# A change to a kernel

A Trainium2 kernel in raw Bass. Each change is traced through the code before it is run; then its result is given, and at the end why.

## The inputs

From the reference program:

~~~python
D_MODEL = 1024
BATCH = 1
SEQ = 256
DEPTH = 2
HEAD_DIM = 64
N_HEADS = 16
D_MIX = N_HEADS * HEAD_DIM
N_HEADS_A = 8
N_KV_A = 2
WINDOW = 128
N_HEADS_B = 4
MOBA_BLOCK = 256
MOBA_TOPK = 3
N_HEADS_C = 4
C_KV_LATENT = 128
N_IDX_HEADS = 4
IDX_DIM = 64
DSA_TOPK = 256
D_FF = 2816
N_BUCKETS = 32
MAX_DISTANCE = 128
RMS_EPS = 1e-6
Q_BLOCK = 128
A_Q = N_HEADS_A * HEAD_DIM
A_KV = N_KV_A * HEAD_DIM
B_QKV = N_HEADS_B * HEAD_DIM
C_Q = N_HEADS_C * HEAD_DIM
C_QIDX = N_IDX_HEADS * IDX_DIM
COL_SIZES = (A_Q, A_KV, A_KV, B_QKV, B_QKV, B_QKV, C_Q, C_KV_LATENT, C_QIDX, IDX_DIM, N_IDX_HEADS)
D_IN = A_Q + 2 * A_KV + 3 * B_QKV + C_Q + C_KV_LATENT + C_QIDX + IDX_DIM + N_IDX_HEADS
N_MIXERS = 2
N_CONV_LAYERS = (DEPTH + 1) // 2
N_ATTN_LAYERS = DEPTH // 2
CONV_WIDTH = 31
HEAD_DIM_2 = D_MODEL // N_HEADS
D_ATTN = N_HEADS * HEAD_DIM_2
BLOCK_Q = 128
LN_EPS = 1e-5
_first_inputs = second_inputs
_narrow_inputs = second_inputs
ATTN_WIDTH = N_HEADS * HEAD_DIM
def setup_inputs(seed=0):
    out = dict(first_inputs(seed))
    for name, value in second_inputs(seed + 1).items():
        if name != "x":
            out[name + "_2"] = value
    for name, value in third_inputs(seed + 2).items():
        if name != "x":
            out[name + "_3"] = value
    return out
def setup_inputs(seed=0):
    import zlib
    import numpy as np
    out = dict(_drawn_inputs(seed))
    spreads = {}
    factors = {'l0_attn_norm_3': 8.0,
     'l0_w_in_3': 3.757,
     'l0_cmp_pe_k_3': 8.0,
     'l0_cmp_w1_k_3': 8.0,
     'l0_cmp_w2_k_3': 8.0,
     'l0_cmp_pe_v_3': 64.0,
     'l0_cmp_w1_v_3': 8.0,
     'l0_cmp_w2_v_3': 7.749,
     'l0_w_out_3': 3.55,
     'l0_ffn_norm_3': 8.0,
     'l0_peer_wq_3': 8.0,
     'l0_peer_keys_3': 8.0,
     'l0_peer_u_3': 8.0,
     'l0_peer_v_3': 8.0,
     'l1_attn_norm_3': 8.0,
     'l1_w_in_3': 3.092,
     'l1_f_bias_3': 64.0,
     'l1_w_out_3': 3.064,
     'l1_ffn_norm_3': 22.883,
     'l1_peer_wq_3': 8.0,
     'l1_peer_keys_3': 8.0,
     'l1_peer_u_3': 8.0,
     'l1_peer_v_3': 8.0,
     'final_norm_3': 7.846}
    for name, (base, spread) in spreads.items():
        noise = np.random.default_rng([zlib.crc32(name.encode()), seed]).standard_normal(out[name].shape)
        drawn = base * np.exp(spread * noise) if base else spread * noise
        out[name] = __import__('jax').numpy.asarray(drawn.astype(out[name].dtype))
    for name, factor in factors.items():
        out[name] = (out[name] * factor).astype(out[name].dtype)
    return out
~~~

## The kernel

This version passes the check below. Parts that the changes do not touch are left out, as marked.

~~~python
import math
from contextlib import ExitStack
import numpy as np
import concourse.bass as bass
from concourse import mybir
F32 = mybir.dt.float32
F32R = mybir.dt.float32r
U32 = mybir.dt.uint32
ALU = mybir.AluOpType
ACT = mybir.ActivationFunctionType
AX_X = mybir.AxisListType.X
P = 128
T = 256
TT = T // P
D = 1024
DC = D // P
HD = 64
NH = 16
NP = NH // 2
FF = 2816
FC = FF // P
SLAB = 2048
# ... lines 23 to 31 left out
NKEYS = 128
# ... lines 33 to 35 left out
QUARTER = NKEYS // 4
LAG = QUARTER // 2
ROUNDS = NKEYS // 2
BATCH = 8
# ... lines 40 to 81 left out
CONST_AT = {}
# ... lines 83 to 98 left out
VEC_W = _at
# ... lines 100 to 106 stand in the diff
        self.step, self.count, self.start = step, 0, 0
    def up(self):
        self.count += self.step
        return self.sem
    def at(self, n):
        return self.start + n * self.step
class Views:
    pass
class Machine:
# ... lines 116 to 140 stand in the diff
        self.rounded, self.slab_done = signal("slab_rounded"), signal("slab_done")
        self.rest_dve, self.rest_pool = signal("slab_rest_dve"), signal("slab_rest_pool")
        self.x_done = signal("x_done")
        self.squared, self.squares_added = signal("squared"), signal("squares_added")
        self.summed, self.meaned, self.rooted = signal("squares_summed"), signal("mean_ready"), signal("root_ready")
        self.scaled, self.h_rounded, self.h_ready = signal("scaled"), signal("h_rounded"), signal("h_ready")
# ... lines 147 to 152 stand in the diff
        self.collected_act, self.collected_dve = signal("collected_act"), signal("collected_dve")
        self.table_filled, self.lines_made, self.lines_copied = signal("table_filled"), signal("lines_made"), signal("lines_copied")
        self.bias_turned, self.bias_copied = signal("bias_turned"), signal("bias_copied")
# ... lines 156 to 181 left out
        self.rest_at, counts = [], {True: 0, False: 0}
        for name, j in plan:
# ... lines 184 to 193 stand in the diff
        return self.x_done, self.x_done.start - 3 + j
    def const(self, name):
        at, width, rows = CONST_AT[name]
        return self.consts[0:rows, at:at + width]
    def vec(self, name, k=0, n=1):
        at = VEC_AT[name][0]
        return self.vectors[:, at + k:at + k + n]
    def carve(self, *dims, dt=None):
# ... lines 202 to 208 stand in the diff
            return view
        return view.rearrange(f"p ({' '.join(names)}) -> p {' '.join(names)}", **dict(zip(names, dims)))
    def width(self, m):
# ... lines 212 to 215 left out
def attention_order(n_items, stages):
    for tick in range(n_items + 7):
        for stage in reversed(range(8)):
            if stage in stages and 0 <= tick - stage < n_items:
# ... lines 220 to 226 stand in the diff
    return v
def norm_views(k, v):
    v.square, v.rstd = k.carve(DC, T), k.carve(T)
def attention_views(k, v):
    v.probs, v.probs_t, v.stats = k.carve(5, 2, T), k.carve(3, 2, T), k.carve(6, 16)
# ... lines 232 to 246 stand in the diff
    v.bias = k.carve(NH, T)
# ... lines 248 to 258 left out
    k.taken = mark
# ... lines 260 to 263 left out
        for pair in range(NP):
# ... lines 265 to 289 left out
    k.taken = mark
# ... lines 291 to 311 left out
    k.taken = 3 * DC * T
    v.h = k.carve(DC, T)
    norm_views(k, v)
    k.taken = 0
# ... lines 316 to 321 left out
    k.taken = 3 * DC * T
# ... lines 323 to 326 left out
    k.taken = 0
    qkv_views(k, v)
    k.taken = mark
# ... lines 330 to 334 left out
        for pair in range(NP):
# ... lines 336 to 361 left out
    k.taken = mark
# ... lines 363 to 371 left out
    k.taken = mark
# ... lines 373 to 388 left out
    v.hidden = k.carve(LAG, 2, T)
# ... lines 390 to 393 left out
    k.taken = mark
    v.keys, v.chosen, v.s = k.carve(2 * PH, P), k.carve(TT, 3, NSEL), k.carve(PH, 4, P)
    v.q, v.cand, v.at = k.carve(2, T), k.carve(2, TT, 256), k.carve(2, TT, TOPK, dt=U32)
    v.best, v.found, v.index = k.carve(2, 4, TOPK), k.carve(2, 4, TOPK, dt=U32), k.carve(2, 4, TOPK)
    v.part, v.ranks = k.carve(4, TOPK, dt=U32), k.carve(4, TOPK)
    v.hot = k.firsts[:, 0:4 * TOPK * TOPK].rearrange("p (j n) -> p j n", n=TOPK)
    v.small = k.carve(TT, 3, PH)
    v.tops = [v.chosen[:, i, 2, :].rearrange("p (h j) -> p h j", h=PH) for i in range(TT)]
    k.taken = mark
    v.gate_map = k.carve(QUARTER, T)
    v.firsts = k.firsts.rearrange("p (b n) -> p b n", n=P)
    v.seconds = k.seconds.rearrange("p (b a n) -> p b a n", a=2, n=QUARTER)
    v.matches = k.carve(2, BATCH, QUARTER)
    v.seq = [("query", j) for j in range(PH)] + [("up", r) for r in range(LAG)]
    for r in range(ROUNDS):
        v.seq += [("down", r)] + [("up", r + LAG)] * (r + LAG < ROUNDS)
    v.up_at = [v.seq.index(("up", r)) for r in range(ROUNDS)]
    v.down_at = [v.seq.index(("down", r)) for r in range(ROUNDS)]
# ... lines 412 to 416 left out
class TensorE:
    def __init__(self, k):
        self.k, self.slab = k, 0
    def take(self):
        k = self.k
        n = self.slab
# ... lines 423 to 429 stand in the diff
        nc.tensor.matmul(out, lhs[0], rhs[1], start=False, stop=False, **options)
        return nc.tensor.matmul(out, lhs[1], rhs[0], start=False, stop=last, **options)
    def stage_enters(self, consts):
        k = self.k
        ready, value = k.x_ready(0)
# ... lines 435 to 450 stand in the diff
        width = by_token or T
        w = [part[:, 0:DC * width].rearrange("p (k n) -> p k n", k=DC) for part in (high, low)]
        for half in range(2):
            for c in range(DC):
# ... lines 455 to 457 left out
                cols = slice(half * P, (half + 1) * P)
# ... lines 459 to 464 left out
    def out_project(self, first_chunk):
        k, nc = self.k, self.k.nc
        for j in range(DC // 2):
# ... lines 468 to 472 left out
            for half in range(2):
                for c in range(DC):
                    if j == 0 and half == 0:
                        nc.tensor.wait_ge(k.h_ready.sem, k.h_ready.at(first_chunk + c + 1))
                    cols = slice(half * P, (half + 1) * P)
                    mm = self.product(bank[:, half * T:(half + 1) * T], [part[:, c, cols] for part in w],
                                      (k.h[:, c, 0, :], k.h[:, c, 1, :]), c == 0, c == DC - 1)
            mm.then_inc(k.slab_done.up())
    def down(self, hidden_at, hidden_values, first, last):
        k, nc = self.k, self.k.nc
        high, low = self.take()
        for e in range(2):
            nc.tensor.wait_ge(k.hidden_ready.sem, k.hidden_ready.at(hidden_values[e]))
            hidden = k.hidden[:, hidden_at + e, 0, :], k.hidden[:, hidden_at + e, 1, :]
            for c in range(DC):
                cols = slice(e * D + c * P, e * D + (c + 1) * P)
# ... lines 489 to 528 stand in the diff
        for j in range(NH // 2):
# ... lines 530 to 537 left out
        for stage, n in attention_order(len(v.items), (SCORES, TURN, VALUES)):
# ... lines 539 to 569 left out
    def mixer_one(self, v, l):
# ... lines 571 to 578 stand in the diff
            self.project_slab(n, k.banks[n % 3], by_token)
            if n == 1:
                nc.tensor.wait_ge(k.small.sem, k.small.at(3))
# ... lines 582 to 610 left out
        self.out_project(DC)
# ... lines 612 to 618 stand in the diff
            self.project_slab(c, k.banks[c % 3])
        nc.tensor.wait_ge(k.padded.sem, k.padded.at(1))
        n_act = n_pool = 0
        for m in range(CONV_ON_PE * TAPS):
            c, tap = DC - CONV_ON_PE + m // TAPS, m % TAPS
            bank = k.banks[4 + c % 2]
# ... lines 625 to 652 left out
            self.project_slab(n, k.banks[n % 3], by_token)
# ... lines 654 to 660 stand in the diff
            for n in range(NP):
                hd = part * NP + n
                rows = slice(HD * (hd % 2), HD * (hd % 2) + HD)
                bank = k.banks[n % 2]
# ... lines 665 to 669 left out
            for n in range(NP):
                bank = k.banks[2 + n % 2]
                nc.tensor.wait_ge(k.masked.sem, k.masked.at(part * NP + n + 1))
# ... lines 673 to 678 left out
            for pair in range(NP // 2):
                bank = k.banks[4 + pair % 2]
# ... lines 681 to 693 left out
            nc.tensor.wait_ge(k.collected_act.sem, k.collected_act.at((part + 1) * NP // 2))
        self.out_project(DC)
# ... lines 696 to 702 stand in the diff
            mm = nc.tensor.matmul(k.banks[6][0:NH, 0:T], v.w_f[:, n, :], v.h[:, n, :], start=(n == 0), stop=(n == DC - 1))
# ... lines 704 to 707 left out
        self.out_project(DC)
# ... lines 709 to 715 stand in the diff
                nc.tensor.wait_ge(k.evacuated.sem, k.evacuated.at(n - 2))
            self.project_slab(n, k.banks[n % 3], by_token)
            if kind == "rope":
# ... lines 719 to 721 left out
                nc.tensor.matmul(k.banks[3 + turns % 2], k.const("rot"), v.raws[:, turns % 2], start=True, stop=True).then_inc(k.rotated.up())
                turns += 1
        nc.tensor.wait_ge(k.small.sem, k.small.at(4))
# ... lines 725 to 782 left out
        self.out_project(DC)
# ... lines 784 to 790 stand in the diff
# ... lines 791 to 813 left out
        bank = k.banks[6 + hd % 2]
# ... lines 815 to 826 left out
        high, low = self.take()
        bank = k.banks[4 + r % 2]
# ... lines 829 to 838 left out
        bank = k.banks[6 + b % 2]
# ... lines 840 to 851 left out
class ScalarE:
    def __init__(self, k):
        self.k, self.slab = k, 0
    def round_slab(self):
        k, nc = self.k, self.k.nc
        m = self.slab
        if m == len(k.plan):
            return
        self.slab += 1
        width = k.width(m)
        nc.scalar.wait_ge(k.arrived[m % RING].sem, 16 * (m // RING + 1))
        if m >= PARTS:
            nc.scalar.wait_ge(k.slab_done.sem, m - PARTS + 1)
        nc.scalar.activation(k.high[m % PARTS][:, 0:width], k.slabs[m % RING][:, 0:width], ACT.Copy).then_inc(k.rounded.up())
    def stage_enters(self, consts):
        k = self.k
        ready, value = k.x_ready(0)
# ... lines 869 to 874 left out
    def norm(self, v):
        k, nc = self.k, self.k.nc
        for j in range(DC // 2):
            ready, value = k.x_ready(j)
            nc.scalar.wait_ge(ready.sem, value)
            nc.scalar.activation(v.square[:, 2 * j:2 * j + 2, :], k.x[:, 2 * j:2 * j + 2, :], ACT.Square).then_inc(k.squared.up())
        self.root(v.rstd)
    def root(self, rstd):
        k, nc = self.k, self.k.nc
        nc.scalar.wait_ge(k.meaned.sem, k.meaned.at(1))
        nc.scalar.activation(rstd, rstd, ACT.Sqrt).then_inc(k.rooted.up())
# ... lines 886 to 898 left out
    def evacuate(self, n, dst, bank):
        k, nc = self.k, self.k.nc
        nc.scalar.wait_ge(k.slab_done.sem, k.slab_done.at(n + 1))
        nc.scalar.activation(dst, bank, ACT.Copy).then_inc(k.evacuated.up())
    def projected(self, n, by_token):
        return self.k.banks[n % 3].rearrange("p (a t) -> p a t", a=2)[:, :, 0:by_token or T]
    def ffn(self, v, gain, first):
        k, nc = self.k, self.k.nc
        self.stage_enters(False)
        if k.slab_done.start:
            nc.scalar.wait_ge(k.slab_done.sem, k.slab_done.start)
        for c in range(DC):
            ready, value = k.x_ready(c // 2)
            nc.scalar.wait_ge(ready.sem, value)
# ... lines 913 to 934 stand in the diff
            it = v.items[n]
            keys = P * (it["tile"] + 1)
            small = v.stats[:, n % 6, :]
# ... lines 938 to 953 left out
                nc.scalar.activation(v.o[:, it["pair"], it["tile"] * P:(it["tile"] + 1) * P], k.banks[6 + n % 2][:, 0:P],
                                     ACT.Copy).then_inc(k.collected_act.up())
# ... lines 956 to 1028 left out
        for part in range(2):
# ... lines 1030 to 1069 left out
        for n, (kind, dst, by_token) in enumerate(v.jobs):
# ... lines 1071 to 1174 left out
        high = k.banks[6 + b % 2].rearrange("p (t a n) -> p a n t", t=BATCH, a=2)[:, 0]
        nc.scalar.activation(v.gate_map[:, :, t0:t0 + BATCH], high, ACT.Copy).then_inc(k.halfway.up())
    def separate(self, v, r):
# ... lines 1178 to 1181 left out
        at = 2 * (r % 2)
        nc.scalar.activation(k.hidden[:, at:at + 2, 0, :], v.hidden[:, r % LAG], ACT.Copy).then_inc(k.hidden_rounded.up())
class VectorE:
    def __init__(self, k):
        self.k, self.slab = k, 0
    def rest_slab(self):
        k, nc = self.k, self.k.nc
        m = self.slab
        if m == len(k.plan):
            return
        self.slab += 1
        if rest_on_pool(*k.plan[m]):
# ... lines 1194 to 1200 stand in the diff
        instruction.then_inc(k.dve_step.up())
        k.nc.vector.wait_ge(k.dve_step.sem, k.dve_step.count)
    def stage_enters(self, consts):
        k = self.k
        ready, value = k.x_ready(0)
        k.nc.vector.wait_ge(ready.sem, value)
        if consts:
            k.nc.vector.wait_ge(k.move.sem, 16)
    def inverse_root(self, rstd, sums, summed, n):
        k, nc = self.k, self.k.nc
        nc.vector.wait_ge(k.summed.sem, k.summed.at(summed))
        nc.vector.tensor_scalar(rstd, sums, 1.0 / n, EPS, ALU.mult, ALU.add).then_inc(k.meaned.up())
        nc.vector.wait_ge(k.rooted.sem, k.rooted.at(1))
        self.then(nc.vector.reciprocal(rstd, rstd))
# ... lines 1215 to 1227 stand in the diff
        for c in range(DC):
            self.h_rest(c, v.h[:, c, :])
    def h_rest(self, c, src, first=0):
        k, nc = self.k, self.k.nc
        nc.vector.wait_ge(k.h_rounded.sem, k.h_rounded.at(first + c + 1))
        nc.vector.tensor_tensor(k.h[:, c, 1, :], src, k.h[:, c, 0, :], ALU.subtract).then_inc(k.h_ready.up())
    def out_project(self, v, base, bias=None):
        k, nc = self.k, self.k.nc
        for j in range(DC // 2):
            self.rest_slab()
            both = k.x[:, 2 * j:2 * j + 2, :]
            bank = k.banks[j % 2].rearrange("p (a t) -> p a t", a=2)
# ... lines 1240 to 1243 left out
            for a in range(2):
                x = k.x[:, 2 * j + a, :]
                add = nc.vector.scalar_tensor_tensor(out=x, in0=bank[:, a, :], scalar=k.vec(bias, 2 * j + a), in1=x, op0=ALU.add, op1=ALU.add)
# ... lines 1247 to 1250 left out
    def add_down(self, scale, slabs):
        k, nc = self.k, self.k.nc
        nc.vector.wait_ge(k.slab_done.sem, k.slab_done.at(slabs))
        for j in range(DC // 2):
            both = k.x[:, 2 * j:2 * j + 2, :]
            nc.vector.scalar_tensor_tensor(out=both, in0=k.banks[j].rearrange("p (a t) -> p a t", a=2), scalar=scale, in1=both,
                                           op0=ALU.mult, op1=ALU.add).then_inc(k.x_done.up())
    def ffn(self, v, gain, first):
        k, nc = self.k, self.k.nc
        self.stage_enters(False)
        for c in range(DC):
# ... lines 1262 to 1296 stand in the diff
            nc.vector.wait_ge(k.bias_turned.sem, k.bias_turned.at(j + 1))
            nc.vector.tensor_copy(v.bias[:, 2 * j:2 * j + 2, :], k.banks[4 + j % 3].rearrange("p (a t) -> p a t", a=2)).then_inc(k.bias_copied.up())
    def attention(self, v):
        k, nc = self.k, self.k.nc
        for stage, n in attention_order(len(v.items), (SHIFT, NORMALISE, COLLECT)):
            it = v.items[n]
            keys = P * (it["tile"] + 1)
            p, small = v.probs[:, n % 5, :, 0:keys], v.stats[:, n % 6, :]
# ... lines 1305 to 1330 left out
                        mul = nc.vector.tensor_scalar(row, row, small[:, 8 + e:9 + e], it["gate"][:, e:e + 1], ALU.mult, ALU.mult)
# ... lines 1332 to 1335 left out
                dst = v.o[:, it["pair"], it["tile"] * P:(it["tile"] + 1) * P]
                nc.vector.wait_ge(k.valued.sem, k.valued.at(n + 1))
                if it["add"] >= 0:
                    nc.vector.wait_ge(k.collected_dve.sem, k.collected_dve.at(it["add"] + 1))
# ... lines 1340 to 1451 left out
        for part in range(2):
# ... lines 1453 to 1482 left out
        self.then(nc.vector.scalar_tensor_tensor(out=v.f, in0=v.f, scalar=0.0, in1=v.soft, op0=ALU.min, op1=ALU.subtract))
        at = CONST_AT["ones"][0]
# ... lines 1485 to 1491 left out
    def nsa(self, v):
# ... lines 1493 to 1497 left out
        for n, (kind, dst, _) in enumerate(v.jobs):
# ... lines 1499 to 1532 left out
        for i in range(TT):
# ... lines 1534 to 1536 left out
            for e in range(2):
                bias = nc.vector.scalar_tensor_tensor(
# ... lines 1539 to 1663 left out
        at = slice(b % 2 * BATCH, b % 2 * BATCH + BATCH)
# ... lines 1665 to 1667 left out
        cols = iota[:, quarter * QUARTER:(quarter + 1) * QUARTER].unsqueeze(1).to_broadcast([P, BATCH, QUARTER])
# ... lines 1669 to 1684 left out
        at = v.gate_map[:, :, t0:t0 + BATCH]
        low = k.banks[6 + b % 2].rearrange("p (t a n) -> p a n t", t=BATCH, a=2)[:, 1]
# ... lines 1687 to 1693 left out
        at = 2 * r % QUARTER
        nc.vector.tensor_tensor(v.hidden[:, r % LAG], v.gate_map[:, at:at + 2, :], v.hidden[:, r % LAG], ALU.mult).then_inc(k.multiplied.up())
    def separate(self, v, r):
        k, nc = self.k, self.k.nc
        at = 2 * (r % 2)
        nc.vector.wait_ge(k.hidden_rounded.sem, k.hidden_rounded.at(r + 1))
        nc.vector.tensor_tensor(k.hidden[:, at:at + 2, 1, :], v.hidden[:, r % LAG], k.hidden[:, at:at + 2, 0, :], ALU.subtract).then_inc(k.hidden_ready.up())
class GpSimd:
    def __init__(self, k):
        self.k, self.slab = k, 0
    def rest_slabs(self, end):
        k, nc = self.k, self.k.nc
        while self.slab < min(end, len(k.plan)):
            m = self.slab
            self.slab += 1
# ... lines 1709 to 1715 stand in the diff
        ready, value = k.x_ready(0)
        k.nc.gpsimd.wait_ge(ready.sem, value)
        if consts:
            k.nc.gpsimd.wait_ge(k.move.sem, 16)
    def ffn(self, v, first):
        k, nc = self.k, self.k.nc
        self.stage_enters(False)
        for j in range(DC // 2):
            nc.gpsimd.wait_ge(k.squared.sem, k.squared.at(j + 1))
            pair = v.square[:, 2 * j:2 * j + 2, :]
            if j == 1:
                nc.gpsimd.tensor_tensor(v.squares, v.square[:, 0:2, :], pair, ALU.add).then_inc(k.squares_added.up())
# ... lines 1728 to 1772 left out
        for n, (kind, dst, _) in enumerate(v.jobs):
# ... lines 1774 to 1800 left out
class SyncE:
    def __init__(self, k):
        self.k = k
    def load_slabs(self):
# ... lines 1805 to 1812 stand in the diff
        nc.sync.wait_ge(k.x_done.sem, k.x_done.count)
        nc.sync.dma_start(k.out, k.x).then_inc(k.stored.up(), 16)
        nc.sync.wait_ge(k.stored.sem, k.stored.count)
def program(nc, dram, out, ctx, stages):
    k = Machine(nc, dram, out, ctx, plan_of(stages))
    pe, act, dve, pool, sp = TensorE(k), ScalarE(k), VectorE(k), GpSimd(k), SyncE(k)
    k.bias_views = bias_lines_views(k)
    nc.scalar.dma_start(k.x, dram["x"]).then_inc(k.small.up(), 16)
    nc.scalar.dma_start(k.vectors, dram["vectors"]).then_inc(k.small.up(), 16)
    nc.gpsimd.dma_start(k.consts, dram["consts"]).then_inc(k.move.up(), 16)
    sp.load_slabs()
# ... lines 1824 to 1831 stand in the diff
            pe.ffn(v, first)
            act.ffn(v, args[0], first)
            dve.ffn(v, args[0], first)
# ... lines 1835 to 1875 left out
def plan_of(stages):
# ... lines 1877 to 1884 stand in the diff
            plan += [(f"keys_up{l}", r) for r in range(LAG)]
            for r in range(ROUNDS):
                plan += [(f"keys_down{l}", r)] + [(f"keys_up{l}", r + LAG)] * (r + LAG < ROUNDS)
# ... lines 1888 to 1909 left out
    k, cols = w.shape
# ... lines 1911 to 1923 left out
    for name, (at, width, rows) in CONST_AT.items():
# ... lines 1925 to 1956 left out
        up = i["w_kv_up_c"][l]
# ... lines 1958 to 1994 left out
def build(nc, arrays, stages):
    dram = {n: nc.dram_tensor(f"in_{n}", v.shape, F32, kind="ExternalInput").ap() for n, v in arrays.items()}
    out = nc.dram_tensor("out_x", [P, DC, T], F32, kind="ExternalOutput").ap()
    scratch = nc.dram_tensor("bias_lines", [NH, 384], F32)
    dram["bias_lines"] = scratch.ap()
    dram["bias_skew"] = bass.AP(scratch, 0, [[1, P], [384, NH], [1, T]])
    dram["bias_rows"] = nc.dram_tensor("bias_rows", [P, NH, T], F32).ap()
# ... lines 2002 to 2012 left out
~~~

## The check

Each version is built for the chip and then run in the instruction-level simulator with its race detector on. The run must end, and the outputs must be finite and agree with the reference within bounds. A version can fail by a data race, a semaphore race, a deadlock, NaN or inf, wrong values, a read of memory that it has not written, or a refusal by the build. The simulator fills memory that was never written with NaN and refuses most reads of bytes that still belong to an earlier tile. The race detector takes semaphore waits and drains, with what follows from them, as order. Queue order serves between TensorE's matmuls and transposes, except in the row-tile case below; on another engine it does not order a compute instruction's write after an earlier compute instruction's read, whatever the distance. It also counts as data races, when nothing orders them, two engines on one PSUM bank and 32-partition quadrant, reads included; two matmuls from different row tiles of one tiling mode into one bank and quadrant; and two Pool instructions in which different Q7 cores both read or both write the same 16 partitions, the cores being counted from each operand's start partition. A wait on an engine's compute instruction covers its earlier compute instructions. Most reads of SBUF or PSUM bytes last written under another tensor's name are refused, padding included.

## Change 1, to the kernel above

~~~diff
--- before.py
+++ after.py
@@ -100,7 +100,7 @@
 RING = 4
 PARTS = 3
 AHEAD = 2
-ROOM = 18400
+HIDDEN_W = FC * 2 * T
 class Signal:
     def __init__(self, ctx, nc, name, step=1):
         self.sem = ctx.enter_context(nc.semaphore(name))
@@ -116,25 +116,35 @@
     def __init__(self, nc, dram, out, ctx, plan):
         self.nc, self.dram, self.out, self.plan = nc, dram, out, plan
         self.signals = []
-        def sbuf(name, width, dt=F32):
-            return ctx.enter_context(nc.sbuf_tensor(name, [P, width], dt))[:, :]
+        at = -(-nc.sbuf_base // 64) * 64
+        end = nc.sbuf_usable_end // 64 * 64
+        def sbuf(name, width, dt=F32, alias=None):
+            nonlocal at
+            place = at if alias is None else alias
+            if alias is None:
+                at += -(-4 * width // 64) * 64
+            assert place + 4 * width <= end, (name, place, width)
+            return nc.alloc_sbuf_tensor_at(name, [P, width], dt, offset=place)[:, :]
         def signal(name, step=1):
             self.signals.append(Signal(ctx, nc, name, step))
             return self.signals[-1]
         psum = ctx.enter_context(nc.psum_tensor("psum", [P, 8 * BANK], F32))
         self.banks = [psum[:, i * BANK:(i + 1) * BANK] for i in range(8)]
         self.bank_pairs = [psum[:, 2 * i * BANK:2 * (i + 1) * BANK].rearrange("p (e k) -> p e k", e=2) for i in range(4)]
+        places = [at + 4 * SLAB * i for i in range(RING)]
         self.slabs = [sbuf(f"slab{i}", SLAB) for i in range(RING)]
+        self.low = [sbuf(f"slab_low{i}", SLAB, F32R, place) for i, place in enumerate(places)]
         self.high = [sbuf(f"slab_high{i}", SLAB, F32R) for i in range(PARTS)]
-        self.low = [sbuf(f"slab_low{i}", SLAB, F32R) for i in range(PARTS)]
         self.x = sbuf("x", DC * T).rearrange("p (c t) -> p c t", t=T)
         self.h = sbuf("h_parts", DC * 2 * T, F32R).rearrange("p (c a t) -> p c a t", a=2, t=T)
-        self.hidden = sbuf("hidden_parts", 4 * 2 * T, F32R).rearrange("p (c a t) -> p c a t", a=2, t=T)
-        self.firsts = sbuf("firsts", 2 * BATCH * P, F32R)
-        self.seconds = sbuf("seconds", 2 * BATCH * 2 * QUARTER, F32R)
         self.consts = sbuf("consts", CONST_W)
         self.vectors = sbuf("vectors", VEC_W)
-        self.room = sbuf("room", ROOM)
+        self.room_words = (end - at) // 64 * 16
+        room_end = at + 4 * self.room_words
+        self.room = sbuf("room", self.room_words)
+        self.hidden = sbuf("hidden_parts", HIDDEN_W, F32R, room_end - 4 * HIDDEN_W).rearrange("p (c a t) -> p c a t", a=2, t=T)
+        self.firsts = sbuf("firsts", 2 * BATCH * P, F32R, room_end - 4 * 2 * BATCH * P)
+        self.seconds = sbuf("seconds", 2 * BATCH * 2 * QUARTER, F32R, room_end - 4 * (2 * BATCH * P + 2 * BATCH * 2 * QUARTER))
         self.taken = 0
         self.arrived = [signal(f"slab_arrived{i}", 16) for i in range(RING)]
         self.small, self.move, self.stored = signal("small_load", 16), signal("pool_move", 16), signal("stored", 16)
@@ -147,6 +157,7 @@
         self.evacuated = signal("evacuated")
         self.dve_step, self.act_step, self.pool_step, self.pe_step = (signal(f"{e}_step") for e in ("dve", "act", "pool", "pe"))
         self.up_scaled, self.gated, self.multiplied = signal("up_scaled"), signal("gated"), signal("multiplied")
+        self.up_copied, self.up_added, self.pair_done = signal("up_copied"), signal("up_added"), signal("pair_done")
         self.hidden_rounded, self.hidden_ready = signal("hidden_rounded"), signal("hidden_ready")
         self.scored, self.biased, self.shifted, self.exped = (signal(n) for n in ("scored", "biased", "shifted", "exped"))
         self.normed, self.turned, self.settled, self.valued = (signal(n) for n in ("normed", "turned", "settled", "valued"))
@@ -184,10 +195,12 @@
             on_pool = rest_on_pool(name, j)
             counts[on_pool] += 1
             self.rest_at.append((self.rest_pool if on_pool else self.rest_dve, counts[on_pool]))
-    def begin(self):
+    def begin(self, stage, before):
         for signal in self.signals:
             signal.start = signal.count
         self.taken = 0
+        self.first_pair = 0 if before in ("ffn", None) else 1
+        self.sum_bank = self.banks[1 if before == "ffn" and stage != "ffn" else 7]
     def x_ready(self, j):
         if self.x_done.start == 0:
             return self.small, 32
@@ -202,7 +215,7 @@
         width = math.prod(dims)
         view = self.room[:, self.taken:self.taken + width]
         self.taken += width
-        assert self.taken <= ROOM, self.taken
+        assert self.taken <= self.room_words, self.taken
         view = view if dt is None else view.bitcast(dt)
         names = "abcd"[:len(dims)]
         if len(dims) == 1:
@@ -220,7 +233,7 @@
                 yield stage, tick - stage
 SCORES, SHIFT, EXPONENT, NORMALISE, TURN, SETTLE, VALUES, COLLECT = range(8)
 def bias_lines_views(k):
-    k.taken = ROOM - 16 - 2 * 384 - NH * T
+    k.taken = k.room_words - HIDDEN_W - 16 - 2 * 384 - NH * T
     v = Views()
     v.table, v.line_a, v.line_b, v.raw_bias = k.carve(16), k.carve(384), k.carve(384), k.carve(NH, T)
     k.taken = 0
@@ -232,15 +245,7 @@
 def ffn_views(k):
     v = Views()
     v.square, v.squares, v.rstd = k.carve(DC, T), k.carve(2, T), k.carve(T)
-    v.both, v.acts = k.carve(2, 2, T), k.carve(2, T)
-    v.seq = []
-    for r in range(FC // 2 + 1):
-        if r < FC // 2:
-            v.seq += [("up", 2 * r), ("up", 2 * r + 1)]
-        if r > 0:
-            v.seq += [("down", r - 1)]
-    v.up_at = [v.seq.index(("up", f)) for f in range(FC)]
-    v.down_at = [v.seq.index(("down", r)) for r in range(FC // 2)]
+    v.seconds, v.both, v.acts = k.carve(2, 2, T), k.carve(2, 2, T), k.carve(2, T)
     return v
 def mixer_one_views(k):
     v = Views()
@@ -423,7 +428,7 @@
         self.slab += 1
         rest, value = k.rest_at[n]
         k.nc.tensor.wait_ge(rest.sem, value)
-        return k.high[n % PARTS], k.low[n % PARTS]
+        return k.high[n % PARTS], k.low[n % RING]
     def product(self, out, lhs, rhs, first, last, **options):
         nc = self.k.nc
         nc.tensor.matmul(out, lhs[0], rhs[0], start=first, stop=False, **options)
@@ -435,16 +440,21 @@
         k.nc.tensor.wait_ge(ready.sem, value)
         if consts:
             k.nc.tensor.wait_ge(k.move.sem, 16)
-    def norm(self, v, bank):
-        k, nc = self.k, self.k.nc
+    def x_read(self, j):
+        ready, value = self.k.x_ready(j)
+        self.k.nc.tensor.wait_ge(ready.sem, value)
+    def norm(self, v):
+        k, nc = self.k, self.k.nc
+        bank = k.sum_bank
         for c in range(DC):
             if c % 2 == 0:
                 nc.tensor.wait_ge(k.squared.sem, k.squared.at(c // 2 + 1))
             mm = nc.tensor.matmul(bank[:, 0:T], k.const("ones"), v.square[:, c, :], start=(c == 0), stop=(c == DC - 1))
         mm.then_inc(k.summed.up())
+        self.x_read(3)
     def norm_stage(self, v):
         self.stage_enters(True)
-        self.norm(v, self.k.banks[7])
+        self.norm(v)
     def project_slab(self, n, bank, by_token=0):
         k, nc = self.k, self.k.nc
         high, low = self.take()
@@ -489,40 +499,62 @@
                 mm = self.product(k.banks[c // 2][:, (c % 2) * T:(c % 2 + 1) * T], (high[:, cols], low[:, cols]), hidden,
                                   first and e == 0 and c % 2 == 0, last and e == 1, skip_group_check=True)
         mm.then_inc(k.slab_done.up())
+    def product_wide(self, out, lhs, rhs, first, last, **options):
+        nc = self.k.nc
+        nc.tensor.matmul(out, lhs[0], rhs, start=first, stop=False, **options)
+        return nc.tensor.matmul(out[:, 0, :], lhs[1], rhs[:, 0, :], start=False, stop=last, **options)
     def ffn(self, v, first):
         k, nc = self.k, self.k.nc
         self.stage_enters(False)
-        for kind, n in v.seq:
-            if kind == "down":
-                self.down(2 * (n % 2), (2 * n + 1, 2 * n + 2), n == 0, n == FC // 2 - 1)
-                continue
+        for f in range(FC):
             high, low = self.take()
             w = [part.rearrange("p (a k n) -> p a k n", a=2, k=DC) for part in (high, low)]
-            bank = k.banks[4 + n % 3]
-            if n >= 3:
-                nc.tensor.wait_ge(k.up_scaled.sem, k.up_scaled.at(n - 2))
+            at = (f + k.first_pair) % 4
+            pair = k.bank_pairs[at].rearrange("p e (a t) -> p e a t", a=2)
+            if f >= 4:
+                nc.tensor.wait_ge(k.up_added.sem, k.up_added.at(f - 3))
+            else:
+                self.x_read(3 if k.first_pair and at == 0 else at)
+            if f < 4 and at == 3:
+                nc.tensor.wait_ge(k.meaned.sem, k.meaned.at(1))
+                if first:
+                    nc.tensor.wait_ge(k.lines_copied.sem, 1)
             for a in range(2):
                 for c in range(DC):
-                    if n == 0 and a == 0:
+                    if f == 0 and a == 0:
                         nc.tensor.wait_ge(k.h_ready.sem, k.h_ready.at(c + 1))
-                    mm = self.product(bank[:, a * T:(a + 1) * T], [part[:, a, c, :] for part in w],
-                                      (k.h[:, c, 0, :], k.h[:, c, 1, :]), c == 0, c == DC - 1)
+                    mm = self.product_wide(pair[:, a], [part[:, a, c, :] for part in w], k.h[:, c], c == 0, c == DC - 1)
             mm.then_inc(k.slab_done.up())
-            if n == 0:
+            if f == 0:
                 nc.tensor.wait_ge(k.squares_added.sem, k.squares_added.at(3))
                 nc.tensor.wait_ge(k.move.sem, 16)
                 nc.tensor.matmul(k.banks[7][:, 0:T], k.const("ones"), v.squares[:, 0, :], start=True, stop=False)
                 nc.tensor.matmul(k.banks[7][:, 0:T], k.const("ones"), v.squares[:, 1, :], start=False, stop=True).then_inc(k.summed.up())
-            if n == 1 and first:
+            if f == 1 and first:
+                nc.tensor.wait_ge(k.meaned.sem, k.meaned.at(1))
                 self.bias_lines()
+        for r in range(FC // 2):
+            high, low = self.take()
+            for e in range(2):
+                f = 2 * r + e
+                nc.tensor.wait_ge(k.hidden_ready.sem, k.hidden_ready.at(f + 1))
+                for n in range(DC):
+                    c = (n + 4 + 2 * k.first_pair) % DC if f == 0 else n
+                    if f == 0 and n % 2 == 0:
+                        nc.tensor.wait_ge(k.up_added.sem, k.up_added.at(FC - 3 + n // 2))
+                    cols = slice(e * D + c * P, e * D + (c + 1) * P)
+                    mm = self.product_wide(k.banks[c].rearrange("p (a t) -> p a t", a=2), (high[:, cols], low[:, cols]), k.hidden[:, f],
+                                           f == 0, f == FC - 1)
+                    if f == FC - 1 and c in (1, 3, 5):
+                        mm.then_inc(k.pair_done.up())
+            mm.then_inc(k.slab_done.up())
     def bias_lines(self):
         k, nc = self.k, self.k.nc
         b = k.bias_views
         nc.tensor.wait_ge(k.table_filled.sem, 1)
         nc.tensor.wait_ge(k.small.sem, 48)
-        nc.tensor.matmul(k.banks[0][0:8, 0:384], b.table[0:33, 0:8], k.const("hotA"), start=True, stop=True)
-        nc.tensor.matmul(k.banks[1][0:8, 0:384], b.table[0:33, 8:16], k.const("hotB"), start=True, stop=True).then_inc(k.lines_made.up())
-        nc.tensor.wait_ge(k.lines_copied.sem, 1)
+        nc.tensor.matmul(k.banks[6][0:8, 0:384], b.table[0:33, 0:8], k.const("hotA"), start=True, stop=True)
+        nc.tensor.matmul(k.banks[7][0:8, 0:384], b.table[0:33, 8:16], k.const("hotB"), start=True, stop=True).then_inc(k.lines_made.up())
     def turn_bias(self):
         k, nc = self.k, self.k.nc
         nc.tensor.wait_ge(k.move.sem, k.skewed_at)
@@ -571,8 +603,9 @@
         k, nc = self.k, self.k.nc
         self.stage_enters(True)
         if l == 0:
+            self.x_read(3)
             self.turn_bias()
-        self.norm(v, k.banks[7])
+        self.norm(v)
         for n, (_, by_token) in enumerate(v.jobs):
             if n >= 3:
                 nc.tensor.wait_ge(k.evacuated.sem, k.evacuated.at(n - 2))
@@ -612,7 +645,7 @@
     def conv(self, v):
         k, nc = self.k, self.k.nc
         self.stage_enters(True)
-        self.norm(v, k.banks[7])
+        self.norm(v)
         for c in range(DC):
             if c >= 3:
                 nc.tensor.wait_ge(k.conv_gated.sem, k.conv_gated.at(c - 2))
@@ -654,7 +687,7 @@
     def stick(self, v):
         k, nc = self.k, self.k.nc
         self.stage_enters(True)
-        self.norm(v, k.banks[7])
+        self.norm(v)
         self.qkv(v)
         nc.tensor.wait_ge(k.evacuated.sem, k.evacuated.at(len(v.jobs)))
         for part in range(2):
@@ -696,7 +729,7 @@
     def fox(self, v):
         k, nc = self.k, self.k.nc
         self.stage_enters(True)
-        self.norm(v, k.banks[7])
+        self.norm(v)
         self.qkv(v)
         nc.tensor.wait_ge(k.small.sem, k.small.at(1))
         for n in range(DC):
@@ -709,7 +742,7 @@
     def nsa(self, v):
         k, nc = self.k, self.k.nc
         self.stage_enters(True)
-        self.norm(v, k.banks[7])
+        self.norm(v)
         turns = 0
         for n, (kind, _, by_token) in enumerate(v.jobs):
             if n >= 3:
@@ -784,7 +817,7 @@
     def peer(self, v):
         k, nc = self.k, self.k.nc
         self.stage_enters(True)
-        self.norm(v, k.banks[7])
+        self.norm(v)
         for hd in range(PH):
             if hd >= 3:
                 nc.tensor.wait_ge(k.evacuated.sem, k.evacuated.at(hd - 2))
@@ -913,22 +946,30 @@
             nc.scalar.activation(k.h[:, c, 0, :], k.x[:, c, :], ACT.Copy, scale=k.vec(gain, c)).then_inc(k.h_rounded.up())
         for j in range(DC // 2):
             nc.scalar.activation(v.square[:, 2 * j:2 * j + 2, :], k.x[:, 2 * j:2 * j + 2, :], ACT.Square).then_inc(k.squared.up())
-        for kind, n in v.seq:
+        for tick in range(FC + 2):
+            if tick < FC:
+                self.round_slab()
+            if tick == 0:
+                self.root(v.rstd)
+            if tick == 1 and first:
+                nc.scalar.dma_start(k.bias_views.table[0:32, :], k.dram["bias_table"]).then_inc(k.small.up(), 16)
+            if tick >= 2:
+                f = tick - 2
+                nc.scalar.wait_ge(k.multiplied.sem, k.multiplied.at(f + 1))
+                nc.scalar.activation(k.hidden[:, f, 0, :], v.acts[:, f % 2, :], ACT.Copy).then_inc(k.hidden_rounded.up())
+            if 1 <= tick <= FC:
+                f = tick - 1
+                gate = v.both[:, f % 2, 0]
+                nc.scalar.wait_ge(k.up_scaled.sem, k.up_scaled.at(f + 1))
+                nc.scalar.activation(gate, gate, ACT.Silu).then_inc(k.gated.up())
+            if tick < FC:
+                f = tick
+                nc.scalar.wait_ge(k.slab_done.sem, k.slab_done.at(f + 1))
+                if f >= 2:
+                    nc.scalar.wait_ge(k.up_added.sem, k.up_added.at(f - 1))
+                nc.scalar.activation(v.seconds[:, f % 2], k.bank_pairs[(f + k.first_pair) % 4][:, :, T:2 * T], ACT.Copy).then_inc(k.up_copied.up())
+        for r in range(FC // 2):
             self.round_slab()
-            if kind == "down":
-                continue
-            if n == 0:
-                self.root(v.rstd)
-            if n == 1 and first:
-                nc.scalar.dma_start(k.bias_views.table[0:32, :], k.dram["bias_table"]).then_inc(k.small.up(), 16)
-            gate = v.both[:, n % 2, 0]
-            nc.scalar.wait_ge(k.up_scaled.sem, k.up_scaled.at(n + 1))
-            nc.scalar.activation(gate, gate, ACT.Silu).then_inc(k.gated.up())
-            r = n // 2
-            if r >= 2 and n % 2 == 0:
-                nc.scalar.wait_ge(k.slab_done.sem, k.slab_done.at(v.down_at[r - 2] + 1))
-            nc.scalar.wait_ge(k.multiplied.sem, k.multiplied.at(n + 1))
-            nc.scalar.activation(k.hidden[:, n % 4, 0, :], v.acts[:, n % 2, :], ACT.Copy).then_inc(k.hidden_rounded.up())
     def attention(self, v):
         k, nc = self.k, self.k.nc
         for stage, n in attention_order(len(v.items), (EXPONENT, SETTLE, COLLECT)):
@@ -1194,7 +1235,7 @@
             return
         width = k.width(m)
         nc.vector.wait_ge(k.rounded.sem, m + 1)
-        nc.vector.tensor_tensor(k.low[m % PARTS][:, 0:width], k.slabs[m % RING][:, 0:width], k.high[m % PARTS][:, 0:width],
+        nc.vector.tensor_tensor(k.low[m % RING][:, 0:width], k.slabs[m % RING][:, 0:width], k.high[m % PARTS][:, 0:width],
                                 ALU.subtract).then_inc(k.rest_dve.up())
     def then(self, instruction):
         k = self.k
@@ -1215,13 +1256,13 @@
     def norm_stage(self, v, gain):
         k, nc = self.k, self.k.nc
         self.stage_enters(True)
-        self.inverse_root(v.rstd, k.banks[7][:, 0:T], 1, D)
+        self.inverse_root(v.rstd, k.sum_bank[:, 0:T], 1, D)
         for c in range(DC):
             nc.vector.scalar_tensor_tensor(out=k.x[:, c, :], in0=k.x[:, c, :], scalar=k.vec(gain, c), in1=v.rstd,
                                            op0=ALU.mult, op1=ALU.mult).then_inc((k.x_done if c % 2 else k.dve_step).up())
     def normed_input(self, v, gain):
         k, nc = self.k, self.k.nc
-        self.inverse_root(v.rstd, k.banks[7][:, 0:T], 1, D)
+        self.inverse_root(v.rstd, k.sum_bank[:, 0:T], 1, D)
         for c in range(DC):
             nc.vector.scalar_tensor_tensor(out=v.h[:, c, :], in0=k.x[:, c, :], scalar=k.vec(gain, c), in1=v.rstd,
                                            op0=ALU.mult, op1=ALU.mult).then_inc(k.scaled.up())
@@ -1262,35 +1303,55 @@
             nc.vector.wait_ge(k.h_rounded.sem, k.h_rounded.at(c + 1))
             nc.vector.scalar_tensor_tensor(out=k.h[:, c, 1, :], in0=k.x[:, c, :], scalar=k.vec(gain, c), in1=k.h[:, c, 0, :],
                                            op0=ALU.mult, op1=ALU.subtract).then_inc(k.h_ready.up())
-        for kind, n in v.seq:
+        for tick in range(FC + 2):
+            if tick < FC:
+                self.rest_slab()
+            if tick == 0:
+                self.inverse_root(v.rstd, k.sum_bank[:, 0:T], 1, D)
+            if tick == 1 and first:
+                self.bias_lines()
+            if tick >= 2:
+                f = tick - 2
+                act = v.acts[:, f % 2, :]
+                nc.vector.wait_ge(k.hidden_rounded.sem, k.hidden_rounded.at(f + 1))
+                nc.vector.tensor_tensor(k.hidden[:, f, 1, :], act, k.hidden[:, f, 0, :], ALU.subtract).then_inc(k.hidden_ready.up())
+            if 1 <= tick <= FC:
+                f = tick - 1
+                both = v.both[:, f % 2]
+                nc.vector.wait_ge(k.gated.sem, k.gated.at(f + 1))
+                if f >= 2:
+                    nc.vector.wait_ge(k.hidden_ready.sem, k.hidden_ready.at(f - 1))
+                nc.vector.tensor_tensor(v.acts[:, f % 2, :], both[:, 1], both[:, 0], ALU.mult).then_inc(k.multiplied.up())
+            if tick < FC:
+                f = tick
+                both = v.both[:, f % 2]
+                nc.vector.wait_ge(k.up_copied.sem, k.up_copied.at(f + 1))
+                if f >= 2:
+                    nc.vector.wait_ge(k.multiplied.sem, k.multiplied.at(f - 1))
+                nc.vector.tensor_tensor(both, k.bank_pairs[(f + k.first_pair) % 4][:, :, 0:T], v.seconds[:, f % 2], ALU.add).then_inc(k.up_added.up())
+                nc.vector.wait_ge(k.up_added.sem, k.up_added.at(f + 1))
+                nc.vector.tensor_tensor(both, both, v.rstd.unsqueeze(1).to_broadcast([P, 2, T]), ALU.mult).then_inc(k.up_scaled.up())
+        for r in range(FC // 2):
             self.rest_slab()
-            if kind == "down":
-                continue
-            if n == 0:
-                self.inverse_root(v.rstd, k.banks[7][:, 0:T], 1, D)
-            if n == 1 and first:
-                self.bias_lines()
-            both = v.both[:, n % 2]
-            nc.vector.wait_ge(k.slab_done.sem, k.slab_done.at(v.up_at[n] + 1))
-            if n >= 2:
-                nc.vector.wait_ge(k.multiplied.sem, k.multiplied.at(n - 1))
-            nc.vector.tensor_tensor(both, k.banks[4 + n % 3].rearrange("p (a t) -> p a t", a=2),
-                                    v.rstd.unsqueeze(1).to_broadcast([P, 2, T]), ALU.mult).then_inc(k.up_scaled.up())
-            nc.vector.wait_ge(k.gated.sem, k.gated.at(n + 1))
-            if n >= 2:
-                nc.vector.wait_ge(k.hidden_ready.sem, k.hidden_ready.at(n - 1))
-            act = v.acts[:, n % 2, :]
-            nc.vector.tensor_tensor(act, both[:, 1], both[:, 0], ALU.mult).then_inc(k.multiplied.up())
-            nc.vector.wait_ge(k.hidden_rounded.sem, k.hidden_rounded.at(n + 1))
-            nc.vector.tensor_tensor(k.hidden[:, n % 4, 1, :], act, k.hidden[:, n % 4, 0, :], ALU.subtract).then_inc(k.hidden_ready.up())
-        self.add_down(0.5, len(v.seq))
+        for j in range(DC // 2):
+            both = k.x[:, 2 * j:2 * j + 2, :]
+            if j < 3:
+                nc.vector.wait_ge(k.pair_done.sem, k.pair_done.at(j + 1))
+            else:
+                nc.vector.wait_ge(k.slab_done.sem, k.slab_done.at(FC + FC // 2))
+            for a in range(2):
+                add = nc.vector.scalar_tensor_tensor(out=both, in0=k.bank_pairs[j][:, :, a * T:(a + 1) * T], scalar=0.5, in1=both,
+                                                     op0=ALU.mult, op1=ALU.add)
+                if a == 0:
+                    self.then(add)
+            add.then_inc(k.x_done.up())
     def bias_lines(self):
         k, nc = self.k, self.k.nc
         b = k.bias_views
         nc.vector.memset(b.table[32:33, :], MASKED).then_inc(k.table_filled.up())
         nc.vector.wait_ge(k.lines_made.sem, 1)
-        nc.vector.tensor_copy(b.line_a[0:8, :], k.banks[0][0:8, 0:384])
-        nc.vector.tensor_copy(b.line_b[0:8, :], k.banks[1][0:8, 0:384]).then_inc(k.lines_copied.up())
+        nc.vector.tensor_copy(b.line_a[0:8, :], k.banks[6][0:8, 0:384])
+        nc.vector.tensor_copy(b.line_b[0:8, :], k.banks[7][0:8, 0:384]).then_inc(k.lines_copied.up())
     def turn_bias(self, v):
         k, nc = self.k, self.k.nc
         for j in range(NH // 2):
@@ -1709,7 +1770,7 @@
             if rest_on_pool(*k.plan[m]):
                 width = k.width(m)
                 nc.gpsimd.wait_ge(k.rounded.sem, m + 1)
-                nc.gpsimd.tensor_tensor(k.low[m % PARTS][:, 0:width], k.slabs[m % RING][:, 0:width], k.high[m % PARTS][:, 0:width],
+                nc.gpsimd.tensor_tensor(k.low[m % RING][:, 0:width], k.slabs[m % RING][:, 0:width], k.high[m % PARTS][:, 0:width],
                                         ALU.subtract).then_inc(k.rest_pool.up())
     def stage_enters(self, consts):
         k = self.k
@@ -1805,8 +1866,7 @@
         k, nc = self.k, self.k.nc
         for m, (name, j) in enumerate(k.plan):
             if m >= RING:
-                rest, value = k.rest_at[m - RING]
-                nc.sync.wait_ge(rest.sem, value)
+                nc.sync.wait_ge(k.slab_done.sem, m - RING + 1)
             nc.sync.dma_start(k.slabs[m % RING][:, 0:k.width(m)], k.dram[name][j]).then_inc(k.arrived[m % RING].up(), 16)
     def store(self):
         k, nc = self.k, self.k.nc
@@ -1824,8 +1884,10 @@
     for _ in range(AHEAD):
         act.round_slab()
         dve.rest_slab()
+    before = None
     for stage, *args in stages:
-        k.begin()
+        k.begin(stage, before)
+        before = stage
         if stage == "ffn":
             v, first = ffn_views(k), len(args) == 4
             pool.ffn(v, first)
@@ -1877,8 +1939,7 @@
     plan = []
     for stage, *args in stages:
         if stage == "ffn":
-            for r in range(FC // 2 + 1):
-                plan += [(args[1], 2 * r), (args[1], 2 * r + 1)] * (r < FC // 2) + [(args[2], r - 1)] * (r > 0)
+            plan += [(args[1], f) for f in range(FC)] + [(args[2], r) for r in range(FC // 2)]
         if stage == "peer":
             l = args[0]
             plan += [(f"wq{l}", j) for j in range(8)]
~~~

### Trace

1. The diff, hunk by hunk.
 - `ROOM` goes; `HIDDEN_W = 22*2*256 = 11264` words. SBUF is placed by hand: `low[i]` on the bytes of `slabs[i]`, and `hidden`, `firsts`, `seconds` on the tail of `room`.
 - New signals `up_copied`, `up_added`, `pair_done`. `begin` sets `first_pair` and `sum_bank`. The `carve` limit and `bias_lines_views` move.
 - `ffn_views` drops `seq` and adds `seconds`.
 - TensorE: `low[n % RING]`, `x_read`, `norm` on `sum_bank`, `product_wide`, a new `ffn` (22 ups over four bank pairs, then 11 downs over eight banks), bias lines in banks 6 and 7.
 - ScalarE and VectorE ffn become tick loops; x is added pair by pair.
 - Pool: `low[m % RING]`. Sync: a load waits for `slab_done`. The plan puts ups first.

2. Space. The old layout held three lows (24576 bytes), hidden 8192, firsts 8192 and seconds 4096 outside the room: 45056 bytes. The new tail is 4*11264 = 45056 bytes, so the room grows by exactly what it lends, plus slack. Old views stay within 18400 words. ffn views take 2048+512+256+1024+1024+512 = 5376. `raw_bias` ends at `room_words - HIDDEN_W`, the first word of `hidden`. The old end and the 64-byte rounding cannot be totalled, since `CONST_W` and `VEC_W` are left out; only small rounding could eat into the 18400.

3. Tail aliases. Peer uses hidden slots 0 to 3, the first 8192 bytes of the tail; firsts and seconds take the last 12288. They are disjoint. Each is written and read under its own name, and no printed room view enters the tail.

4. Slab and low on the same bytes. Is anything overwritten early? For slab m: the DMA writes under the slab name, ACT reads it, DVE or Pool waits `rounded >= m+1` and subtracts elementwise in place, writing under `low`, and PE reads `low[n % RING]`. The next DMA into the place, m+4, waits `slab_done >= m+1`, which PE raises after its last read. `high[m % 3]` is rewritten after `slab_done >= m-2`; that implies the rest of m-3 was finished, because PE's `take` waited for it. The DMA issues only when its predecessor on `arrived[m % 4]` is spent, so that semaphore has one DMA in flight. Closed.

5. `product_wide`. The first matmul sends `k.h[:, c]` (2*256 = 512 columns) to one whole 2 KiB bank; the second adds lhs[1]*rhs[0] to the first half. The two halves sum to hi*hi + lo*hi + hi*lo, the old three terms. The Trainium skill allows 512 moving columns and one bank per matmul. The first start covers the bank, so no group's start clears another's bits: `pair[:, a]` picks bank e=a. The stop falls on half of the bank only; the zero region is per bank and quadrant, and `last_mm` has no effect on the chip. The group check is not printed, a small residual.

6. Up loop, banks. f=0 on pair `first_pair`. ACT waits `slab_done.at(f+1)` and copies `T:2T` of both banks to `seconds[f%2]`; DVE waits `up_copied.at(f+1)` before reading `0:T`, so ACT and DVE are never together in the pair. The DVE add takes one PSUM and one SBUF input, which is legal. PE at f=4 waits `up_added.at(1)`, item 0, same pair. At f=21 it waits `at(18)`, item 17, same pair. Closed.

7. SBUF slots in the ticks. `seconds[f%2]` is rewritten after `up_added.at(f-1)`, item f-2. `both[f%2]` is rewritten after `multiplied.at(f-1)`, item f-2, and that multiply had waited for `gated`. The in-place scale waits `up_added.at(f+1)`. `acts[f%2]` waits `hidden_ready.at(f-1)`, whose subtraction waited `hidden_rounded`, so both readers are finished. Hidden has one slot per f, so nothing is recycled.

8. Deadlock? Tick 10: ACT rounds slab 12, needing `slab_done` 10, already met by its copy at tick 9. It rounds item 8 after `multiplied.at(9)`, which DVE gave at its tick 9; Silu of item 9 needs `up_scaled.at(10)`, DVE tick 9; the copy needs PE slab 10, whose rest came at tick 8. DVE tick 10 needs only ACT's tick 10. At ticks 22 and 23 no slab is rounded; downs 0 and 1 were rounded at ticks 20 and 21. Then slab 24 needs `slab_done` 22. Sync needs one slab less than ACT. No cycle appears. Pool's left-out rest calls still count 33 slabs per ffn, and the first four slabs keep their order.

9. Sums and bias lines. After f=0 PE writes bank 7. Its old readers are finished, since `squares_added.at(3)` follows squares of x pair 3, read after `x_ready(3)`. Bias lines reuse banks 6 and 7 after `meaned.at(1)`. Pair 3 is first used at f=3 (or f=2 when `first_pair` is 1), after `meaned` and `lines_copied >= 1`. DVE reaches `bias_lines` at tick 1, after tick 0 finished with slab 0 alone; ACT's table DMA is also at tick 1. PE reaches the lines after slab 1. No cycle.

10. Down, f=0. With `first_pair` 0, items 18, 19, 20, 21 sat in pairs 2, 3, 0, 1; n=0 gives c=4, pair 2, wait `up_added.at(19)`, item 18. n=2 gives c=6 with at(20); n=4 c=0 with at(21); n=6 c=2 with at(22). With `first_pair` 1, c starts at 6, pair 3, which item 18 used. Both match. Last f=21: c=1,3,5 raise `pair_done`, c=7 raises `slab_done`, and DVE waits `slab_done.at(33)` for the last pair.

11. Adding to x. `bank_pairs[j][:, :, a*T:(a+1)*T]` pairs bank 2j+e with x chunk 2j+e. The first add is waited by `then`, the second raises `x_done`: four per stage, as `x_ready` expects.

12. Now `x_done` 1 comes before PE ends its last slab. What may the next stage touch too early? PE still reads hidden, high and low; none is in the next stage's early writes, and ffn's ACT waits `slab_done.start`. Non-ffn norms write bank 1 after `squared.at(1)`, hence after DVE's pair 0 reads; then `x_read(3)` precedes any other bank. Mixer one with l=0 has `x_read(3)` before `turn_bias`. ffn after ffn takes pair f after `x_read(f)`. After an out-projection, banks 0 and 1 alternate, and pair 0 waits `x_read(3)`. Bank 1's sum is read by DVE before it can raise `h_ready`; the projection's own h wait is in left-out lines.

13. Is ffn ever behind peer? `add_down` reads banks 2 and 3 at j=2 and 3, while f=0 would wait `x_read(1)` and then `h_ready.at(1)`, which DVE raises after all of `add_down`. That would not be a race. The stage list is left out; the `_3` inputs carry PEER weights and the final norm and come last, so peer-then-ffn is not indicated.

14. Weighing: no certain fault was met. The riskiest new access is the early reuse of PSUM pairs across stages and at the up-to-down turn; it is closed by `up_added.at(FC - 3 + n // 2)` and `x_read(3 if k.first_pair and at == 0 else at)`. Residual doubts are the rounding of the room and the half-bank stop. The forecast is a pass.

Verdict before the run: it passes the check (chance of passing: 80 in 100).

### Result

The version passed the check. It also gave the right result on a Trainium2 chip.

## Why change 1 passed

A near version failed with a data race:

~~~text
PsumBankConflict: PSUM bank conflict (core 0): DVE READ(psum) and the earlier PE WRITE(psum) both use PSUM bank 4, partitions 0-31, and nothing orders them: the earlier instruction is PE instruction #1061 and engine DVE is only synchronized with PE instructions through #1056.
Prior Instruction I-3108 :  PE Matmult wait:S[pool_move]>=64 out=[dt.float32@psum_set+2048:[[4096, 128], [1, 512]]] in=[dt.float32@room_64_set+14368:[[29728, 128], [1, 512]], dt.float32@consts_62_set+256:[[2528, 128], [1, 128]]] start_tensor_calc=True stop_tensor_calc=True tile_size=(128, 128) tile_position=(0, 0)  update:S[bias_turned]++1
[cut]
~~~

From that version to this one (the hunks that bear on the fault; 14 others are left out):

~~~diff
--- before.py
+++ after.py
@@ -439,6 +441,10 @@
         if consts:
             k.nc.tensor.wait_ge(k.move.sem, 16)
-    def norm(self, v, bank):
-        k, nc = self.k, self.k.nc
+    def x_read(self, j):
+        ready, value = self.k.x_ready(j)
+        self.k.nc.tensor.wait_ge(ready.sem, value)
+    def norm(self, v):
+        k, nc = self.k, self.k.nc
+        bank = k.sum_bank
         for c in range(DC):
             if c % 2 == 0:
@@ -446,7 +452,8 @@
             mm = nc.tensor.matmul(bank[:, 0:T], k.const("ones"), v.square[:, c, :], start=(c == 0), stop=(c == DC - 1))
         mm.then_inc(k.summed.up())
+        self.x_read(3)
     def norm_stage(self, v):
         self.stage_enters(True)
-        self.norm(v, self.k.banks[7])
+        self.norm(v)
     def project_slab(self, n, bank, by_token=0):
         k, nc = self.k, self.k.nc
@@ -503,8 +510,11 @@
             high, low = self.take()
             w = [part.rearrange("p (a k n) -> p a k n", a=2, k=DC) for part in (high, low)]
-            pair = k.bank_pairs[f % 4].rearrange("p e (a t) -> p e a t", a=2)
+            at = (f + k.first_pair) % 4
+            pair = k.bank_pairs[at].rearrange("p e (a t) -> p e a t", a=2)
             if f >= 4:
                 nc.tensor.wait_ge(k.up_added.sem, k.up_added.at(f - 3))
-            if f == 3:
+            else:
+                self.x_read(3 if k.first_pair and at == 0 else at)
+            if f < 4 and at == 3:
                 nc.tensor.wait_ge(k.meaned.sem, k.meaned.at(1))
                 if first:
@@ -594,6 +604,7 @@
         self.stage_enters(True)
         if l == 0:
+            self.x_read(3)
             self.turn_bias()
-        self.norm(v, k.banks[7])
+        self.norm(v)
         for n, (_, by_token) in enumerate(v.jobs):
             if n >= 3:
~~~

The easiest place to break is the handover from an ffn to the next stage. `add.then_inc(k.x_done.up())` releases x pair by pair, while VectorE still has later bank pairs to read. A TensorE stage enters on `k.x_ready(0)`, which covers only pair 0 (banks 0 and 1). In `mixer_one` with `l == 0`, `turn_bias` then writes `k.banks[4 + j % 3]`, starting at bank 4. The ffn's closing add reads bank 4 as part of `k.bank_pairs[2]`. `self.x_read(3)` before `self.turn_bias()` makes TensorE wait for the last add.

The near version lacks that line. Its message names PE #1061, which updates `bias_turned` and writes `psum_set+2048`, 512 words per bank, so bank 4. VectorE was synchronised with PE only through #1056. The DVE read is likely the add at `j` = 2, since the message does not print that instruction.

The rule is the check's, and the Trainium skill agrees: two engines on one bank and 32-partition quadrant must be ordered, reads included. The skill says the chip neither arbitrates nor stalls but raises a collision error; that harm was not run here.

Elsewhere the same early release is covered by `k.sum_bank`, which is bank 1 for a norm after an ffn, by `self.x_read(3)` after the sums in `norm`, and by `self.x_read(3 if k.first_pair and at == 0 else at)` in `ffn`.

The trace in hindsight. The forecast was right. Step 12 decided it: it saw that `x_done` rises before the ffn ends and named `x_read(3)` before `turn_bias`, exactly the line the near version lacks. Step 14 named the reuse of pairs across stages as the riskiest access but quoted only the ffn's waits for it; step 12 had closed the handover to `mixer_one`. 

Open doubts: the message gives the room a row of 29728 words, and `raw_bias` at word 14368 of it, which is 29728 - 11264 - 4096, so the near version has the same tail. Less 11264 the row leaves 18464, above 18400, so step 2's rounding doubt closes. The pass settles step 5's half-bank stop for the check.

Step 8's Pool calls, step 12's projection wait and step 13's stage order rested on left-out lines.

To carry over. When a kernel starts releasing its result piece by piece, list every PSUM bank the next stage writes before its first full wait, and check that each write waits for the piece whose read used that bank, not only for piece 0.
